# A change to a kernel

A Trainium2 kernel in Tile. Each change is traced through the code before it is run; then its result is given, and at the end why.

## The inputs

From the reference program:

~~~python
D_MODEL = 1024
BATCH = 1
SEQ = 1024
DEPTH = 2
N_MIXERS = 2
N_ATTN_LAYERS = (DEPTH + 1) // 2
N_HGRN_LAYERS = DEPTH // 2
ATTN_HEAD_DIM = 64
ATTN_HEADS = D_MODEL // ATTN_HEAD_DIM
DILATED_PATTERNS = ((128, 1), (512, 4), (2048, 16))
N_GROUPS = len(DILATED_PATTERNS)
ROPE_THETA = 10000.0
HGRN_EXPAND = 128
HGRN_HEADS = D_MODEL // HGRN_EXPAND
HGRN_DK = HGRN_EXPAND
HGRN_DV = D_MODEL // HGRN_HEADS
HGRN_CHUNK = 64
D_FF = 4 * D_MODEL
LN_EPS = 1e-5
RMS_EPS = 1e-6
DEEPNORM_ALPHA = (2 * DEPTH) ** 0.25
DEEPNORM_BETA = (8 * DEPTH) ** -0.25
kernel_name = 'hybrid_dilated_attn_hgrn2_deepnorm'
F32 = jnp.float32
_drawn_inputs = setup_inputs
def setup_inputs(seed: int = 0) -> dict:
    key = jax.random.key(seed)
    ks = jax.random.split(key, 13)
    d_attn_in = N_GROUPS * 3 * ATTN_HEADS * ATTN_HEAD_DIM
    d_attn_out = ATTN_HEADS * ATTN_HEAD_DIM
    d_hgrn_in = 2 * HGRN_HEADS * HGRN_DK + HGRN_HEADS * HGRN_DV
    d_hgrn_out = HGRN_HEADS * HGRN_DV
    nrm = lambda k, shape, scale: jax.random.normal(k, shape, F32) * scale
    return {
        'x': nrm(ks[0], (BATCH, SEQ, D_MODEL), 1.0),
        'attn_w_in': nrm(ks[1], (N_ATTN_LAYERS, D_MODEL, d_attn_in), D_MODEL ** -0.5),
        'attn_w_out': nrm(ks[2], (N_ATTN_LAYERS, d_attn_out, D_MODEL), d_attn_out ** -0.5 * DEEPNORM_BETA),
        'hgrn_w_in': nrm(ks[3], (N_HGRN_LAYERS, D_MODEL, d_hgrn_in), D_MODEL ** -0.5),
        'hgrn_w_out': nrm(ks[4], (N_HGRN_LAYERS, d_hgrn_out, D_MODEL), d_hgrn_out ** -0.5 * DEEPNORM_BETA),
        'hgrn_norm_g': 1.0 + nrm(ks[5], (N_HGRN_LAYERS, d_hgrn_out), 0.02),
        'lb_logits': nrm(ks[6], (DEPTH, HGRN_HEADS * HGRN_DK), 0.1),
        'ln_mix_g': 1.0 + nrm(ks[7], (DEPTH, D_MODEL), 0.02),
        'ln_mix_b': nrm(ks[8], (DEPTH, D_MODEL), 0.02),
        'ln_ffn_g': 1.0 + nrm(ks[9], (DEPTH, D_MODEL), 0.02),
        'ln_ffn_b': nrm(ks[10], (DEPTH, D_MODEL), 0.02),
        'ffn_w_up': nrm(ks[11], (DEPTH, D_MODEL, D_FF), D_MODEL ** -0.5),
        'ffn_w_down': nrm(ks[12], (DEPTH, D_FF, D_MODEL), D_FF ** -0.5 * DEEPNORM_BETA),
    }
def setup_inputs(seed=0):
    import zlib
    import numpy as np
    out = dict(_drawn_inputs(seed))
    spreads = {}
    factors = {'hgrn_norm_g': 60.239, 'lb_logits': 8.0}
    for name, (base, spread) in spreads.items():
        noise = np.random.default_rng([zlib.crc32(name.encode()), seed]).standard_normal(out[name].shape)
        drawn = base * np.exp(spread * noise) if base else spread * noise
        out[name] = __import__('jax').numpy.asarray(drawn.astype(out[name].dtype))
    for name, factor in factors.items():
        out[name] = (out[name] * factor).astype(out[name].dtype)
    return out
~~~

## The kernel

This version passes the check below. Parts that the changes do not touch are left out, as marked.

~~~python
import math
from contextlib import ExitStack
import concourse.bass as bass
import concourse.tile as tile
from concourse import mybir
from concourse.masks import make_identity
from concourse._compat import with_exitstack
F32 = mybir.dt.float32
F32R = mybir.dt.float32r
U8 = mybir.dt.uint8
AF = mybir.ActivationFunctionType
ALU = mybir.AluOpType
AX = mybir.AxisListType
P = 128
D = 1024
S = 1024
NK = D // P
HD = 64
NPAIR = 8
DIL = (1, 4, 16)
GORD = (2, 1, 0)
NG = 3
FF = 4096
NFF = FF // P
ALPHA = 4 ** 0.25
LN_EPS = 1e-5
RMS_EPS = 1e-6
CH = 64
NCH = S // CH
NSLOT = 50
NPRE = 2
PREA = 3
SPILL = (6, 5)
NKA = (6, 6)
EARLY = (2, 0)
NAHEAD = 8
NSTAY = 4
LATE = 2
LATEH = 2
LOADH = 7
SPLITH = 4
LAG = 5
LOADUP = 6
SPLITUP = 3
HOLD = 5
LOADDN = 8
SPLITDN = 2
SPLIT3 = 4
SHIFT = 4
LOADW = 8
SPLITW = 5
UNIT0 = 3
RESIDENT = 2
LOADV = 10
COMBV = 7
SPLITV = 5
LOWV = 3
LEADT = 8
SIZES = (3, 3, 3, 3, 3, 3, 3, 3)
ROPES = {3: ((-5, -3, -3, -1, 1, 2), (2, 4, 4, 5, 7, 8), (9, 11, 11, 12, 14, 15)),
         2: ((-4, -2, -2, -1, 1, 2), (2, 4, 4, 5, 7, 8))}
OFFS = (4, 6, 7, 9, 10, 12)
STATS = (11, 12, 14)
MIX = (18, 19, 19, 21, 22, 23, 24, 24, 25, 25, 26, 26, 27, 27)
TAIL = (ROPES[3], OFFS, STATS, MIX)
TSTEP = 7
@with_exitstack
def trunk_kernel(
    ctx: ExitStack,
    tc: tile.TileContext,
    x: bass.AP,
    xT: bass.AP,
    w_attn: bass.AP,
    w_attn_v: bass.AP,
    w_attn_out: bass.AP,
    w_hgrn: bass.AP,
    w_hgrn_v: bass.AP,
    w_hgrn_out: bass.AP,
    hgrn_g: bass.AP,
    lb_logits: bass.AP,
    ln_mix_g: bass.AP,
    ln_mix_b: bass.AP,
    ln_ffn_g: bass.AP,
    ln_ffn_b: bass.AP,
    w_up: bass.AP,
    w_down: bass.AP,
    cos_t: bass.AP,
    sin_t: bass.AP,
    masks: bass.AP,
    cmask: bass.AP,
    smask: bass.AP,
    bsel: bass.AP,
    out: bass.AP,
):
    nc = tc.nc
    cp = ctx.enter_context(tc.tile_pool(name="cp", bufs=1))
    up = ctx.enter_context(tc.tile_pool(name="up", bufs=NSLOT))
    wp = ctx.enter_context(tc.tile_pool(name="wp", bufs=3))
    sp = ctx.enter_context(tc.tile_pool(name="sp", bufs=4))
    ps = ctx.enter_context(tc.tile_pool(name="ps", bufs=1, space=bass.MemoryType.PSUM))
    dp = ctx.enter_context(tc.tile_pool(name="dp", bufs=1, space=bass.MemoryType.DRAM))
    def U(name, dt=F32):
        return up.tile([P, 1024], dt, name=name, tag="u")
    def bank(tag, name):
        return ps.tile([P, 512], F32, name=name, tag=tag, bufs={"mm": 3, "s": 2, "pt": 2, "o": 1}[tag])
    def small(shape, name, bufs=4, dt=F32):
        return sp.tile(shape, dt, name=name, tag=name, bufs=bufs)
    act = nc.scalar.activation
    class in_order:
        def __init__(self, engines):
            self.engines = engines
        def __enter__(self):
            self.first = len(nc.cur_bb.bb.instructions)
        def __exit__(self, *_):
            before = {}
            for i in list(nc.cur_bb.bb.instructions)[self.first:]:
                if i.engine in self.engines:
                    if i.engine in before:
                        tc.add_manual_dep(i, before[i.engine], mybir.DependencyInfo(
                            mybir.DependencyClass.NoSync, mybir.DependencyReason.DATA), reason="in_order")
                    before[i.engine] = i.name
    nc.scalar.preload_act_table_set("natural_log_exp_and_others")
    ident = cp.tile([P, P], F32, name="ident")
    make_identity(nc, ident)
    eps_ln = cp.tile([P, 1], F32, name="eps_ln")
    nc.gpsimd.memset(eps_ln, LN_EPS)
    eps_rms = cp.tile([P, 1], F32, name="eps_rms")
    nc.gpsimd.memset(eps_rms, RMS_EPS)
    one = cp.tile([P, 1], F32, name="one")
    nc.gpsimd.memset(one, 1.0)
    def split(raw, hi, lo):
        act(hi, raw, AF.Copy)
        nc.vector.tensor_sub(lo, raw, hi.bitcast(F32))
    def w_load(ap, name):
        raw = U(name + "r")
        nc.sync.dma_start(raw, ap)
        hi = U(name + "h", F32R)
        lo = U(name + "l", F32R)
        split(raw, hi, lo)
        return hi, lo
    class XT:
        def __init__(self, name):
            self.hi = [U(name + "h", F32R) for _ in range(NK // 2)]
            self.lo = [U(name + "l", F32R) for _ in range(NK // 2)]
        def h(self, k, c=slice(0, 512)):
            return self.hi[k // 2][:, (k % 2) * 512 + c.start:(k % 2) * 512 + c.stop]
        def l(self, k, c=slice(0, 512)):
            return self.lo[k // 2][:, (k % 2) * 512 + c.start:(k % 2) * 512 + c.stop]
    def new_xT(half, name):
        return XT(name)
    def proj(w, xs):
        wh = w[0].rearrange("p (k c) -> p k c", c=P)
        wl = w[1].rearrange("p (k c) -> p k c", c=P)
        o = bank("mm", "pmm")
        for k in range(NK):
            nc.tensor.matmul(o, wh[:, k], xs.h(k), start=k == 0, stop=False)
            nc.tensor.matmul(o, wh[:, k], xs.l(k), start=False, stop=False)
            nc.tensor.matmul(o, wl[:, k], xs.h(k), start=False, stop=k == NK - 1)
        return o
    def rows(ps_t, a, w, t, dm, ks, start, stop):
        n = len(ks)
        for i, k in enumerate(ks):
            ah, al = a[k]
            wh, wl = w[k][:2]
            c = slice(dm * 512, dm * 512 + 512)
            nc.tensor.matmul(ps_t, ah(t), wh[:, c], start=start and i == 0, stop=False)
            nc.tensor.matmul(ps_t, ah(t), wl[:, c], start=False, stop=False)
            nc.tensor.matmul(ps_t, al(t), wh[:, c], start=False, stop=stop and i == n - 1)
    def bcast_rows(ap, name):
        t = U(name)
        nc.sync.dma_start(t, ap.rearrange("(o d) -> o d", o=1).broadcast_to([P, D]))
        return t
    def ln_math(z, gB, bB, store=None):
# ... lines 174 to 185 left out
        nc.vector.tensor_scalar(w[:, 3:4], w[:, 2:3], 1.5, r, op0=ALU.add, op1=ALU.mult)
        if store is not None:
            for i in range(2):
                c = slice(i * 512, i * 512 + 512)
                nc.vector.scalar_tensor_tensor(z[:, c], z[:, c], w[:, 3:4], bB[:, c], op0=ALU.mult, op1=ALU.add)
                nc.sync.dma_start(store[:, c], z[:, c])
            return
        act(z, z, AF.Copy, scale=w[:, 3:4])
        nc.gpsimd.tensor_add(z, z, bB)
    def z_tr(z):
        out_ = []
        for j in range(2):
            pt = bank("pt", "lnpt")
            for i in range(4):
                k = j * 4 + i
                nc.tensor.transpose(pt[:, i * P:(i + 1) * P], z[:, k * P:(k + 1) * P], ident)
            out_.append(pt)
        return out_
    def put(his, los, src, c, eng=None):
        src = src.rearrange("p (k c) -> p k c", c=P)
        for i in range(2):
            hi = his[i].rearrange("p (k c) -> p k c", c=512)[:, :, c]
            lo = los[i].rearrange("p (k c) -> p k c", c=512)[:, :, c]
            act(hi, src[:, 2 * i:2 * i + 2], AF.Copy)
            (eng or nc.vector).tensor_sub(lo, src[:, 2 * i:2 * i + 2], hi.bitcast(F32))
    def ln_tr(t, z, xs):
        x_ = xs[t // 4]
        c = slice((t % 4) * P, (t % 4) * P + P)
        for j, pt in enumerate(z_tr(z)):
            put(x_.hi[2 * j:2 * j + 2], x_.lo[2 * j:2 * j + 2], pt, c)
    class Fast:
        def __init__(self, name, all4=False):
            self.name, self.all4, self.parts, self.raw, self.seen = name, all4, {}, {}, []
        def tiles(self, n):
            if n not in self.parts:
                self.parts[n] = ([U(f"{self.name}{n}h", F32R) for _ in range(2)],
                                 [U(f"{self.name}{n}l", F32R) for _ in range(2)])
            return self.parts[n]
        def h(self, n, k):
            return self.parts[n][0][k // 2][:, (k % 2) * 512:(k % 2) * 512 + 512]
        def l(self, n, k):
            return self.parts[n][1][k // 2][:, (k % 2) * 512:(k % 2) * 512 + 512]
        def keep(self, n, t):
            if (n, t % 4 // 2) not in self.raw:
                self.raw[n, t % 4 // 2] = U(f"{self.name}{n}r")
            return self.raw[n, t % 4 // 2][:, (t % 2) * 512:(t % 2) * 512 + 512]
        def add(self, t, z):
            half, c = t // 4, slice((t % 4) * P, (t % 4) * P + P)
            first = not self.seen or self.seen[0] == half
            self.seen.append(half)
            v, g = nc.vector, nc.gpsimd
            p0, p1 = z_tr(z)
            def scratch(n):
                return wp.tile([P, 512], F32, name=f"fs{n}", tag="p" if n % 2 else "pts")
            def put_(n, src, eng=None):
                put(*self.tiles(n), src, c, eng)
# ... lines 242 to 248 left out
            if first:
                a, b = ("11", "21") if half == 0 else ("12", "22")
                act(self.keep(a, t), p0, AF.Copy)
                act(self.keep(b, t), p1, AF.Copy)
                return
            t1, t2, t3, t4 = (scratch(n) for n in (1, 2, 3, 4))
            if half == 1:
                w12 = scratch(0)
                act(w12, p0, AF.Copy)
                v.tensor_sub(t3, p1, w12)
                g.tensor_sub(t1, w12, self.keep("11", t))
# ... lines 260 to 273 left out
    def parts_of(src, name):
        t = U(name, F32R)
        split(src, t[:, 0:512], t[:, 512:1024])
        return t
    def attention(pre, hc):
# ... lines 279 to 285 left out
        def block(u, t):
            pr, g = u
            return (g * 3 + t) * NPAIR + pr
        pairs = [[(block(u, 1), block(u, 0)) for u in us] for us in groups]
        ORDA = (2, 1, 6, 7, 4, 5, 3)
        seq = [(gi, i, j) for gi in range(len(groups)) for i in ORDA for j in range(SIZES[gi])]
        L, R = slice(0, 512), slice(512, 1024)
# ... lines 293 to 295 left out
        NV = len(vp)
# ... lines 297 to 299 left out
        xtd = dp.tile([7, 2, P, 2048], F32, name="xtd")
        opT, xr, xc = {}, {}, {}
        def load_x(b, q, cs=(slice(0, 1024),)):
            half, k0 = int(b[1]) - 1, (int(b[0]) - 1) * 2048 + q * 1024
            xr.setdefault(b, []).append(U("x" + b))
            for c in cs:
                nc.sync.dma_start(xr[b][q][:, c], xT[half, :, k0 + c.start:k0 + c.stop])
        def make_T(i):
            g = nc.gpsimd
            if i == 5:
                xr["T1"] = [U("xT1") for _ in range(2)]
# ... lines 311 to 324 left out
            hi = [U("xh", F32R) for _ in range(2)]
            lo = [U("xl", F32R) for _ in range(2)]
            made[i] = hi, lo
            if i in (1, 2):
                for q in range(2):
                    for c in (L, R):
                        split(src[q][:, c], hi[q][:, c], lo[q][:, c])
                        yield
                return
            for q in range(2):
                act(hi[q], src[q], AF.Copy)
            yield
            for q in range(2):
                nc.vector.tensor_sub(lo[q], src[q], hi[q].bitcast(F32))
                yield
        def keep_T(i):
            for n, part in enumerate(made[i]):
                for q in range(2):
                    nc.gpsimd.dma_start(xtd[i - 1, n][:, q * 1024:(q + 1) * 1024], part[q].bitcast(F32))
        def get_T(e, n):
            if e >= len(uses):
                return
            i = uses[e]
            if i in (2, 1)[:RESIDENT]:
                opT[e] = made[i]
                return
            opT.setdefault(e, [None, None])[n] = [U("x" + "hl"[n], F32R) for _ in range(2)]
            for q in range(2):
                nc.sync.dma_start(opT[e][n][q].bitcast(F32), xtd[i - 1, n][:, q * 1024:(q + 1) * 1024])
        raw, H = {}, {}
        def load_w(n):
            if n >= len(seq):
                return
            gi, i, j = seq[n]
            for half in {1: (0,), 2: (0,), 6: (0, 1), 7: (0, 1), 3: (0, 1), 5: (1,), 4: (1,)}[i]:
                if (gi, j, half) not in raw:
                    raw[gi, j, half] = U("w" + "ab"[half])
                    nc.sync.dma_start(raw[gi, j, half], w_attn[pairs[gi][j][half]])
        comb = {}
        def split_w_(n):
# ... lines 365 to 380 left out
            t = H[n] = U("H", F32R)
            act(t[:, L], src, AF.Copy)
            lows[n] = src
        lows = {}
        def low_w(n):
            if n in lows:
                v = nc.vector
                v.tensor_sub(H[n][:, R], lows.pop(n), H[n][:, L].bitcast(F32))
        vraw, vcomb, vH, vlows, vbank, vout = {}, {}, {}, {}, {}, {}
        def load_v(g, k, cs=(slice(0, 1024),)):
            if (g, k) not in vraw:
                vraw[g, k] = U("wv")
            for c in cs:
                nc.sync.dma_start(vraw[g, k][:, c], w_attn_v[g, k][:, c])
# ... lines 395 to 407 left out
        def split_v(u):
            (g, i), k = vp[u // 4], u % 4
            src = {2: lambda: vraw[g, 4 + k][:, L], 1: lambda: vraw[g, k][:, L], 5: lambda: vcomb[g, k][:, L],
                   6: lambda: vcomb[g, k][:, R], 3: lambda: vcomb[g, k][:, L], 7: lambda: vraw[g, k][:, R],
                   4: lambda: vraw[g, 4 + k][:, R]}[i]()
            t = vH[u] = U("H", F32R)
            act(t[:, L], src, AF.Copy)
            vlows[u] = src
        def low_v(u):
            nc.vector.tensor_sub(vH[u][:, R], vlows.pop(u), vH[u][:, L].bitcast(F32))
        def when_v(u):
            return u - u % 4 if u // 4 >= NV - 2 else u
        def values(n, c):
# ... lines 421 to 426 left out
            bs = vbank[side]
            hi, lo = opT[n]
            rowwise = n >= NV - 2
            for q, k in ((c, x) for x in range(4)) if rowwise else ((x, c) for x in range(4)):
# ... lines 431 to 433 left out
                nc.tensor.matmul(o, hi[k // 2][:, xs], w[:, R], start=False, stop=False, skip_group_check=True)
                nc.tensor.matmul(o, lo[k // 2][:, xs], w[:, L], start=False, stop=end and k == 3, skip_group_check=True)
            for q in ((c,) if rowwise else range(4) if c == 3 else ()):
                name, new, add, done = {2: ("c11", 1, 0, 0), 1: ("c11", 0, 1, 1), 5: ("c22", 1, 0, 0), 6: ("c12", 1, 0, 0),
# ... lines 438 to 443 left out
                else:
                    act(d, bs[q], AF.Copy)
                if done:
                    t, ch = {"c11": (q, 0), "c12": (4 + q, 0), "c21": (q, 1), "c22": (4 + q, 1)}[name]
                    nc.gpsimd.dma_start(vda[g, 4 * ch:4 * ch + 4, t * P:(t + 1) * P, :].rearrange("r p c -> p r c"),
                                      d.rearrange("p (r c) -> p r c", c=P))
        def fetch_v(pr, g):
# ... lines 451 to 463 left out
        mask = cp.tile([P, 384], F32, name="mask")
        sel = cp.tile([P, NG * P], F32R, name="bsel")
        frow = U("frow", F32R)
        mdram = dp.tile([NPAIR, NG, 2, 2, S], F32, name="mdram")
        def constants():
            nc.sync.dma_start(cosT, cos_t)
            nc.sync.dma_start(sinT, sin_t)
            nc.sync.dma_start(mask, masks)
        def constants2():
            selw = wp.tile([P, 512], F32, name="selw", tag="p")[:, :NG * P]
            nc.sync.dma_start(selw, bsel)
            nc.gpsimd.tensor_copy(sel, selw)
            nc.gpsimd.memset(frow.bitcast(F32), 0.0)
        def cls(tl, g):
            d = DIL[g]
            return tl if d == 1 else tl.rearrange("p (r n) -> p n r", r=d)
        def nat(ap, g):
            d = DIL[g]
            return ap if d == 1 else ap.rearrange("p (n r) -> p n r", r=d)
        def rope(e, g, nm):
            rot = U("rot")
            for b4 in range(4):
                o = (b4 ^ 1) * 32
                nc.sync.dma_start(rot[b4 * 32:b4 * 32 + 32, :], e[o:o + 32, :])
            qT = U(nm)
            nc.vector.tensor_mul(cls(qT, g), nat(e, g), nat(cosT, g))
            return qT, (lambda: nc.vector.tensor_mul(rot, rot, sinT),
                        lambda: nc.vector.tensor_add(cls(qT, g), cls(qT, g), nat(rot, g)))
        def pieces(pr, g, qT, kT, vn, og, sS):
            st = {"vn": vn}
            def has_prev(b):
                return (g == 0 and b > 0) or (g == 1 and b % 2 == 1)
            def qk(b0):
                sb = [bank("s", "s").rearrange("p (b k) -> p b k", b=2) for _ in range(2)]
# ... lines 498 to 506 left out
                for j in range(2):
# ... lines 508 to 511 left out
                    p = wp.tile([P, 2, 256], F32, name="p", tag="p")
# ... lines 513 to 520 left out
            def ptr(b):
                p = st.pop(("p", b))
                nb = 2 if has_prev(b) else 1
                pt = bank("pt", "ppt")
                for h in range(2):
                    for i in range(nb):
                        nc.tensor.transpose(pt[:, (h * nb + i) * P:(h * nb + i + 1) * P],
                                            p[:, h, i * P:(i + 1) * P], ident)
                pts = wp.tile([P, 512], F32, name="pts", tag="pts")
                act(pts[:, :2 * nb * P], pt[:, :2 * nb * P], AF.Copy)
                st["pt", b] = pts
            def pv(b):
# ... lines 533 to 544 left out
                if b % 4 == 3:
                    hb = b // 4
                    d = DIL[g]
                    if d == 1:
                        act(og[:, hb * 512:(hb + 1) * 512], o, AF.Copy)
                    else:
                        r = d // 2
                        act(og.rearrange("p (n r) -> p r n", r=d)[:, hb * r:(hb + 1) * r, :],
                            o.rearrange("p (r n) -> p r n", r=r), AF.Copy)
            return [
                [lambda: qk(0)],
# ... lines 556 to 561 left out
        def combine_tr(pr, g, sS, ml):
            pt = bank("pt", "mpt")
            nc.tensor.transpose(pt[:32, 0:P], sS.rearrange("p w a b -> p (w a b)"), ident)
            sr = small([32, P], "sr", 2)
            act(sr, pt[:32, 0:P], AF.Copy)
            yield
            md = mdram[pr, g]
# ... lines 569 to 580 left out
        def combine(pr, ml):
            def cv(tl, g):
                d = DIL[g]
                return tl if d == 1 else tl.rearrange("p (r n) -> p n r", r=d)
# ... lines 585 to 602 left out
            fh = wp.tile([P, 512], F32R, name="fh", tag="p")[:16, :NG * P].rearrange("p (g t) -> p g t", t=P)
            fl = wp.tile([P, 512], F32R, name="fl", tag="pts")[:16, :NG * P].rearrange("p (g t) -> p g t", t=P)
            act(fh, l, AF.Copy)
            yield
            v.tensor_sub(fl, l, fh.bitcast(F32))
            yield
            for g in range(NG):
                for i, f in enumerate((fh, fl)):
                    r = 4 * g + 2 * i
                    nc.sync.dma_start(frow[r:r + 2, :].bitcast(F32).rearrange("h (i t) -> h i t", t=P),
# ... lines 613 to 634 left out
        def at(slot, f):
            fill.setdefault(slot, []).append(f)
        ep, acc = {}, {}
        ml, ogs = {}, {}
        def product(n):
# ... lines 640 to 643 left out
            o, w = acc[j], H.pop(n)
            hi, lo = opT[tuse[n]]
            for k in range(4):
                wh, wl = w[:, k * P:(k + 1) * P], w[:, 512 + k * P:512 + (k + 1) * P]
                c = slice(k % 2 * 512, k % 2 * 512 + 512)
                nc.tensor.matmul(o, wh, hi[k // 2][:, c], start=begin and k == 0, stop=False, skip_group_check=True)
                nc.tensor.matmul(o, wh, lo[k // 2][:, c], start=False, stop=False, skip_group_check=True)
                nc.tensor.matmul(o, wl, hi[k // 2][:, c], start=False, stop=end and k == 3, skip_group_check=True)
            v = nc.vector
# ... lines 653 to 657 left out
            if i == 2:
                act(ex[:, L], o, AF.Copy)
            elif i == 1:
                v.tensor_add(ex[:, L], o, ex[:, L])
            elif i == 6:
                act(ex[:, R], o, AF.Copy)
            elif i == 7:
                act(ey[:, R], o, AF.Copy)
            elif i == 4:
                act(ey[:, L], o, AF.Copy)
            elif i == 5:
                v.tensor_add(ey[:, R], o, ey[:, R])
# ... lines 670 to 672 left out
        def unit_work(gi, a, base):
            pr, g = groups[gi][a]
            if pr not in ml:
                ml[pr] = small([16, 2, NG, P], "ml", 1)
                ogs[pr] = [None] * NG
# ... lines 678 to 680 left out
            def rope_of(t):
                if t == 0:
                    vn.append(fetch_v(pr, g))
                res[a, t], adds[t] = rope(ep.pop((gi, a, 0 if t == 1 else 1)), g, "qT" if t == 0 else "kT")
            def begin():
                ogs[pr][g] = U("og")
                p = pieces(pr, g, res.pop((a, 0)), res.pop((a, 1)), vn.pop(), ogs[pr][g], sS)
                for f in p[0]:
                    f()
                work.extend(p[1:])
# ... lines 691 to 720 left out
        next(first)
        for k in range(4):
            next(first)
            split_v(k)
            low_v(k)
        opT[0] = made[2]
        whens = [when_v(u) for u in range(4 * NV)]
        building = {1: make_T(1)}
        next(building[1])
        for u in range(4 * NV):
            n, c = divmod(u, 4)
            e = n + 2
            if c == 0 and e < NV and uses[e] not in uses[:e]:
                building[e] = make_T(uses[e])
                next(building[e])
            e = n + 1
            if e in building:
                next(building[e], None)
                if c == 3:
                    opT[e] = made[uses[e]]
            if c == 1 and uses[n] not in uses[:n] and uses[n] not in (2, 1)[:RESIDENT]:
                keep_T(uses[n])
            e = (u + LEADT) // 4
            if u % 4 == LEADT % 4 and e < NV and uses[e] in uses[:e]:
                get_T(e, 0)
                get_T(e, 1)
            for x in range(u + 4, 4 * NV):
                (g, i), k = vp[x // 4], x % 4
                if whens[x] - LOADV == u and g:
                    if i == 2:
                        load_v(g, 4 + k)
                    elif i == 1:
                        load_v(g, k)
            if u == 4 * NV - 8:
                constants()
            values(n, c)
            for x in range(4, 4 * NV):
                if max(whens[x] - LOWV, 0) == u and whens[x] >= LOWV:
                    low_v(x)
            for x in range(4, 4 * NV):
                if max(whens[x] - COMBV, 0) == u:
                    comb_v(x)
            for x in range(4, 4 * NV):
                if max(whens[x] - SPLITV, 0) == u:
                    split_v(x)
                    if whens[x] < LOWV:
                        low_v(x)
            m = u - (4 * NV - LOADW)
            if m >= 0:
                load_w(m)
            m = u - (4 * NV - SPLITW)
            if m >= 0:
                split_w_(m)
                if m >= 2:
                    low_w(m - 2)
        for e in (NV, NV + 1):
            for h in range(2):
                if e not in opT or opT[e] is not made.get(uses[e]):
                    get_T(e, h)
        for n in range(len(seq)):
            gi, i, j = seq[n]
            load_w(n + LOADW)
            if j == SIZES[gi] - 2:
                get_T(tuse[n] + 2, 0)
            if j == SIZES[gi] - 1:
                get_T(tuse[n] + 2, 1)
            if n == 18:
                constants2()
            if n == 36:
                hc.append(hgrn_consts())
            if n == len(seq) - 2 * PREA - 3:
                early = pre(oN)
            if n >= len(seq) - 2 * PREA - 1:
                next(early, None)
            product(n)
            for f in fill.pop(n, []):
                f()
            low_w(n + SPLITW - 2)
            split_w_(n + SPLITW)
            if i == 4 and j == SIZES[gi] - 1:
                base = n + 1 + 2 * SIZES[gi]
                work = [unit_work(gi, a, base) for a in range(SIZES[gi])]
                for a in range(SIZES[gi]):
                    adds, rope_of, core, stats, mix = work[a]
                    steps = [f for t in range(2) for f in (lambda rope_of=rope_of, t=t: rope_of(t),
                                                           lambda adds=adds, t=t: adds[t][0](),
                                                           lambda adds=adds, t=t: adds[t][1]())]
                    last = gi == len(groups) - 1
                    tb = TAIL if last else (ROPES[SIZES[gi]], OFFS, STATS, MIX)
                    for k, f in zip(tb[0][a], steps):
                        at(base + k, f)
                    for ks, fs in zip(tb[1:], (core, stats, mix)):
                        for k, f in zip(ks, fs):
                            at(base + (TSTEP if last else 7) * a + k, f)
        order.__exit__()
        lists = [fill.get(n, []) for n in range(len(seq), max(fill) + 1)]
        return oN, lists
    class Out:
        def __init__(self, w_dram, name, mixer):
            self.w_dram, self.name, self.mixer = w_dram, name, mixer
            self.w, self.raw, self.xo = {}, {}, [None, None]
        def load_w(self, k):
            raw = U("wor")
            self.w[k] = (U("woh", F32R), U("wol", F32R), raw)
            self.split_w(k, 0)
        def pre_steps(self, oN):
            for k in range(PREA):
                self.load(k, oN, 0)
                raw = U("wor")
                self.w[k] = (None, None, raw)
                nc.sync.dma_start(raw[:, :512], self.w_dram[k][:, :512])
            def steps():
                for k in range(PREA):
                    raw = self.w[k][2]
                    hi, lo = U("woh", F32R), U("wol", F32R)
                    self.w[k] = hi, lo, raw
                    split(raw[:, :512], hi[:, :512], lo[:, :512])
                    yield
                    self.split_k(k, 0)
                    yield
            return steps()
        def split_w(self, k, dm):
            hi, lo, raw = self.w[k]
            c = slice(dm * 512, dm * 512 + 512)
            nc.sync.dma_start(raw[:, c], self.w_dram[k][:, c])
            split(raw[:, c], hi[:, c], lo[:, c])
            if dm == 1:
                self.w[k] = (hi, lo)
        def load(self, k, oN, h):
            if k >= SPILL[self.mixer]:
                self.raw[k] = oN[k]
                return
            self.raw[k] = U("onr")
            c = slice(h * 512, h * 512 + 512)
            nc.sync.dma_start(self.raw[k][:, c], oN[k][:, c])
        def split_k(self, k, h):
            if self.xo[h] is None:
                self.xo[h] = new_xT(h, self.name + "o")
            split(self.raw[k][:, h * 512:(h + 1) * 512], self.xo[h].h(k), self.xo[h].l(k))
        def pre(self, oN):
            for k in range(NPRE):
                self.load(k, oN, 0)
                self.load_w(k)
            for k in range(NPRE):
                self.split_k(k, 0)
    def outproj_ln(pr, oN, fill, resid, gB_ap, bB_ap, keep):
        a = {}
        w = pr.w
        xo = pr.xo
        name = pr.name
        split_k = pr.split_k
        for k in range(NK):
            a[k] = (lambda t, k=k: xo[t // 4].h(k, slice((t % 4) * P, (t % 4) * P + P)),
                    lambda t, k=k: xo[t // 4].l(k, slice((t % 4) * P, (t % 4) * P + P)))
        nka = NKA[pr.mixer]
        for k in range((PREA, NPRE)[pr.mixer], nka):
            pr.load(k, oN, 0)
            pr.load_w(k)
            split_k(k, 0)
        for k in range(nka):
            pr.split_w(k, 1)
        z = []
        def load_z(t):
            while len(z) <= min(t, 7):
                zt = U("z")
                nc.sync.dma_start(zt, resid(len(z)))
                z.append(zt)
        load_z(2)
        parts = {}
        total = max(len(fill), 1)
        count = [0, 0]
        ticks = 3 * nka + 5 * 7
        def tick():
            count[0] += 1
            while fill and count[1] * ticks < count[0] * total:
                for f in fill.pop(0):
                    f()
                count[1] += 1
        def stage_a(tiles, ks):
            os = [bank("mm", "pmm") for _ in tiles]
            for k in ks:
                for (t, dm), o in zip(tiles, os):
                    rows(o, a, w, t, dm, (k,), k == ks[0], k == ks[-1])
                    tick()
            for (t, dm), o in zip(tiles, os):
                c = slice(dm * 512, dm * 512 + 512)
                nc.vector.scalar_tensor_tensor(z[t][:, c], z[t][:, c], ALPHA, o, op0=ALU.mult, op1=ALU.add)
                parts[t, dm] = ks
        ahead = [k for k in range(NK)]
        def ready(k):
            return len(oN) > k and oN[k] is not None
        def second(n):
            for _ in range(n):
                if ahead and ready(ahead[0]):
                    k = ahead.pop(0)
                    pr.load(k, oN, 1)
                    split_k(k, 1)
        ks = list(range(nka))
        stage_a([(0, 0), (1, 0), (2, 0)], ks)
        for n, (t, dm) in enumerate([(0, 1), (1, 1), (2, 1), (3, 0), (3, 1)]):
            load_z(max(t, 1) + 1)
            if n in (1, 3) and len(w) < NK:
                k = len(w)
                pr.load_w(k)
                pr.split_w(k, 1)
            k = len(ks)
            if k < 7 and ready(k) and k < len(w):
                pr.raw[k] = oN[k]
                split_k(k, 0)
                ks = ks + [k]
            stage_a([(t, dm)], ks)
            if n >= EARLY[pr.mixer]:
                second(2)
        while len(w) < NK:
            k = len(w)
            pr.load_w(k)
            pr.split_w(k, 1)
        while fill:
            for f in fill.pop(0):
                f()
        for k in range(len(ks), NK):
            pr.raw[k] = oN[k]
            split_k(k, 0)
        gB = bcast_rows(gB_ap, "gB")
        bB = bcast_rows(bB_ap, "bB")
        second(NK)
        xn = Fast(name + "f")
        def tr(t):
            xn.add(t, z[t])
        def fin(t, dms=(0, 1)):
            load_z(t)
            for dm in dms:
                o = bank("mm", "pmm")
                c = slice(dm * 512, dm * 512 + 512)
                old = parts.get((t, dm), [])
                rows(o, a, w, t, dm, [k for k in range(NK) if k not in old], True, True)
                if old:
                    nc.vector.tensor_add(z[t][:, c], o, z[t][:, c])
                else:
                    nc.vector.scalar_tensor_tensor(z[t][:, c], z[t][:, c], ALPHA, o, op0=ALU.mult, op1=ALU.add)
            if 1 in dms:
                ln_math(z[t], gB, bB)
                nc.sync.dma_start(keep[t * P:(t + 1) * P, :], z[t])
        fin(0)
        fin(4, (0,))
        fin(1)
        fin(4, (1,))
        fin(2)
        fin(5, (0,))
        fin(3)
        tr(0)
        fin(5, (1,))
        tr(1)
        tr(2)
        fin(6, (0,))
        tr(3)
        fin(6, (1,))
        fin(7)
        late = []
        for t in (4, 5, 6, 7):
            late += [None] * LATE + [lambda t=t: tr(t)]
        return xn, late
    def ffn(li, xf, late, res, gB_ap, bB_ap, last, pre=None):
        hd = hds[li]
        SRC = ("A11", "A12", "S4", "A22", "S1", "S2", "S3")
        NB = ("11", "21", "22", "T4", "T1", "T2", "T3")
        NP = NFF // 2
        v, g = nc.vector, nc.gpsimd
        L, R = slice(0, 512), slice(512, 1024)
        seq = [(p, i) for p in range(NAHEAD) for i in (1, 2)]
        seq += [(p, i) for p in range(NAHEAD) for i in (6, 5, 7, 4, 3)]
        seq += [(p, i) for p in range(NAHEAD, NP) for i in (1, 6, 2, 7, 5, 4, 3)]
        raw, comb, H = {}, {}, {}
        st = [{} for _ in range(NP)]
        def key(p, half, i):
            return p, half, p < NAHEAD and i < 3
        def load_up(n):
            if n >= len(seq):
                return
            p, i = seq[n]
            if i == 6 and NSTAY <= p < NAHEAD:
                t = st[p]["a"] = U("upa")
                nc.sync.dma_start(t[:, L], p1d[li, p])
                nc.sync.dma_start(t[:, R], hd[0, p])
            for half in (0,) if i < 3 else (0, 1):
                k = key(p, half, i)
                if k not in raw:
                    raw[k] = U("w" + "ab"[half])
                    nc.sync.dma_start(raw[k], w_up[li, p + half * NP])
        def split_up(n):
            if n >= len(seq):
                return
            p, i = seq[n]
            wa = raw[key(p, 0, i)]
            a11, a12 = wa[:, L], wa[:, R]
            if i < 3:
                high_up(p, i, (a11, a12)[i - 1])
                return
            wb = raw[key(p, 1, i)]
            a21, a22 = wb[:, L], wb[:, R]
            if i in (6, 7):
                c1 = wp.tile([P, 512], F32, name="wc1", tag="p")
                c2 = wp.tile([P, 512], F32, name="wc2", tag="pts")
                if i == 6:
                    v.tensor_add(c1, a21, a22)
                    v.tensor_sub(c2, c1, a11)
                    comb[p] = {5: c1, 6: c2}
                else:
                    v.tensor_sub(c1, a11, a21)
                    v.tensor_sub(c2, a12, comb[p][6])
                    comb[p].update({7: c1, 3: c2})
            high_up(p, i, a22 if i == 4 else comb[p][i])
        def high_up(p, i, src):
            t = H[p, i] = U("H", F32R)
            act(t[:, L], src, AF.Copy)
            lows.append((t, src))
        lows = []
        def low_up():
            while lows:
                t, src = lows.pop(0)
                v.tensor_sub(t[:, R], src, t[:, L].bitcast(F32))
        def pair_tile(p, name):
            if name not in st[p]:
                st[p][name] = U("up" + name)
            return st[p][name][:, L], st[p][name][:, R]
        def acc(p, i):
            n = "A" if i < 3 else "B" if i in (6, 7) else "D" if i == 4 else "C"
            if n not in st[p]:
                even = ("mm", "mm", "mm")
                odd = ("s", "s", "o")
                tags = odd if p % 2 else even
                st[p][n] = bank("mm" if p < NAHEAD and n == "A" else tags["ABCD".index(n) % 3], "pup")
            return st[p][n]
        def store(p, n, ap):
            nc.sync.dma_start(hd[SRC.index(n), p], ap)
        def square(p, n, c):
            act(c, c, AF.Relu)
            act(c, c, AF.Square)
            if n:
                store(p, n, c)
        def product_up(n):
# ... lines 1062 to 1070 left out
            if i == 1:
                act(p1, o, AF.Copy)
                if NSTAY <= p < NAHEAD:
                    nc.sync.dma_start(p1d[li, p], p1)
# ... lines 1075 to 1104 left out
        def sum_up(n):
            for f, o_, a_, b_, p, name in [sums.pop(0) for _ in range(min(n, len(sums)))]:
                f(o_, a_, b_)
                store(p, name, o_)
        ORD = (1, 6, 7, 5, 4, 2)
        PASS = ((0, 1), (2,), (3,))
# ... lines 1111 to 1113 left out
        def held(n, j):
            if (n, j // 2) not in hold:
                hold[n, j // 2] = U("hold")
            return hold[n, j // 2][:, (j % 2) * 512:(j % 2) * 512 + 512]
# ... lines 1118 to 1149 left out
        def split_down(n):
            if n >= len(steps):
                return
            if n in ops:
                return
            first = len(nc.cur_bb.bb.instructions)
            split_step(n)
            if n - HOLD in begun:
                for i in list(nc.cur_bb.bb.instructions)[first:]:
                    tc.add_manual_dep(i, begun[n - HOLD], mybir.DependencyInfo(
                        mybir.DependencyClass.NoSync, mybir.DependencyReason.DATA), reason="hold")
        def split_step(n):
            i, j, qs = steps[n]
            t, r = rows_.pop(n)
            if i == 3:
                S_ = wp.tile([P, 512], F32R, name="d3s", tag="pts")
                split(t, S_[:, 0:256], S_[:, 256:512])
                if r is not None:
                    keepT[j] = parts_of(r, "dT3")
                ops[n] = S_[:, 0:256], S_[:, 256:512], keepT[j]
# ... lines 1170 to 1173 left out
            S_ = parts_of(t, "dS")
# ... lines 1175 to 1192 left out
        def product_down(n):
# ... lines 1194 to 1200 left out
            begin, end = j == 0 and i in (1, 5, 6, 2), j == NP - 1 and i in (1, 2, 3, 4)
            for n_, q in enumerate(qs):
                h, l = sh[:, n_ * P:(n_ + 1) * P], sl[:, n_ * P:(n_ + 1) * P]
                nc.tensor.matmul(o[q], h, T_[:, L], start=begin, stop=False, skip_group_check=True)
                if n not in begun:
                    begun[n] = list(nc.cur_bb.bb.instructions)[-1].name
                nc.tensor.matmul(o[q], h, T_[:, R], start=False, stop=False, skip_group_check=True)
                nc.tensor.matmul(o[q], l, T_[:, L], start=False, stop=end, skip_group_check=True)
        z, sb, norm, todo = {}, {}, {}, []
        def piece(n, q):
            if (n, q // 2) not in sb:
                sb[n, q // 2] = U("sb" + n)
            return sb[n, q // 2][:, (q % 2) * 512:(q % 2) * 512 + 512]
        def residual(q0):
            for t in range(q0, q0 + 4):
                z[t] = U("z")
                nc.sync.dma_start(z[t], res[t * P:(t + 1) * P, :])
        def mix(t, c, other):
            v.scalar_tensor_tensor(z[t][:, c], z[t][:, c], ALPHA, other, op0=ALU.mult, op1=ALU.add)
        def plus(t, c, o):
            v.tensor_add(z[t][:, c], o, z[t][:, c])
        xn = None if last else Fast(f"f{li}n", True)
        def tr(t):
            xn.add(t ^ 4, z[t])
        def norm_of(t):
            if last:
                ln_math(z[t], norm["g"], norm["b"], out[t * P:(t + 1) * P, :])
                return
            ln_math(z[t], norm["g"], norm["b"])
            nc.sync.dma_start(x3d[t * P:(t + 1) * P, :], z[t])
        step = lambda: next(pre, None)
        def after(n):
# ... lines 1233 to 1241 left out
            if j == NP - 1:
                if i == 1:
                    for q in range(4):
                        act(piece("p1", q), x_[q], AF.Copy)
                elif i == 6:
                    for q in range(4):
# ... lines 1248 to 1262 left out
                elif i == 2:
                    for q in range(4):
                        plus(q, L, y_[q])
                    if not last:
                        for q in (4, 5):
                            todo.extend([None, None, lambda q=q: tr(q), None, None])
# ... lines 1269 to 1279 left out
                elif qs == PASS[1]:
                    plus(qs[0], R, x_[qs[0]])
                    todo.extend([None, lambda: norm_of(2)])
                    if not last:
                        todo.extend([None, step, None, step])
                else:
# ... lines 1286 to 1330 left out
        late = []
        if not last:
            for _ in pre:
                pass
# ... lines 1335 to 1337 left out
    def hgrn_consts():
        lg = cp.tile([P, 2, 8], F32, name="lg")
        nc.sync.dma_start(lg, lb_logits)
        cc = {}
        def c8(name):
            cc[name] = cp.tile([P, 8], F32, name="hc_" + name)
            return cc[name]
# ... lines 1345 to 1347 left out
        e = cp.tile([P, 2, 8], F32, name="hc_e")
# ... lines 1349 to 1361 left out
        def safe_ln(src, name):
            t = c8(name)
            v.tensor_scalar(t, src, 1e-18, None, op0=ALU.max)
            act(t, t, AF.Ln)
            return t
        def cut(t, src, name):
            m = c8(name)
            v.tensor_scalar(m, src, 0.0, None, op0=ALU.is_gt)
            v.tensor_mul(t, t, m)
            v.tensor_scalar(m, m, -1.0, 1e30, op0=ALU.add, op1=ALU.mult)
            v.tensor_add(t, t, m)
        A = safe_ln(lb, "A")
        cut(A, lb, "Am")
        C = safe_ln(oml, "C")
# ... lines 1376 to 1386 left out
        CA = c8("CA")
        v.tensor_sub(CA, C, A)
        g = cp.tile([P, 8], F32, name="hg")
        nc.sync.dma_start(g, hgrn_g)
        cm = cp.tile([P, 512], U8, name="cm")
        cmf = wp.tile([P, 512], F32, name="cmf", tag="p")
# ... lines 1393 to 1395 left out
    class HgrnW:
        def __init__(self):
            self.raw, self.H, self.comb = {}, {}, {}
        def load_v(self, ch, k2):
            t = self.raw[ch, k2] = U("wvr")
            nc.sync.dma_start(t.rearrange("p (k c) -> p k c", c=512),
                              w_hgrn_v[2 * k2:2 * k2 + 2, :, ch * 512:ch * 512 + 512].rearrange("k p c -> p k c"))
        def split_v(self, ch, k):
            r = (k % 2) * 512
            self.H["v", ch, k] = parts_of(self.raw[ch, k // 2][:, r:r + 512], "wv")
        def v_steps(self, ch):
            for n in range(10):
                if n % 2 == 0 and n < 8:
                    self.load_v(ch, n // 2)
                if n >= 2:
                    self.split_v(ch, n - 2)
                yield
        def load(self, i, p):
            f, q = w_hgrn[8 + p], w_hgrn[p]
            L, R = slice(0, 512), slice(512, 1024)
            g = nc.gpsimd
            if i == 2:
                a = self.raw["A", p] = U("wa")
                nc.sync.dma_start(a, f)
                y = self.raw["Y", p] = U("wy")
                nc.sync.dma_start(y[:, L], q[:, L])
                nc.sync.dma_start(y[:, R], f[:, L])
                g.dma_start(y[:, L], q[:, R], accum_op=ALU.add)
                g.dma_start(y[:, R], q[:, L], accum_op=ALU.add)
            elif i == 5:
                y, z = self.raw["Y", p], U("wz")
                self.raw["Z", p] = z
                nc.sync.dma_start(z, f)
                g.dma_start(z[:, R], f[:, L], accum_op=ALU.add)
                for c in (L, R):
                    g.dma_start(z[:, c], y[:, L], accum_op=ALU.add)
            elif i == 7:
                t = self.raw["4", p] = U("w4")
                nc.sync.dma_start(t[:, L], q[:, R])
        def split(self, i, p):
            name, half = {2: ("A", 1), 1: ("A", 0), 5: ("Y", 0), 7: ("Y", 1), 6: ("Z", 0), 3: ("Z", 1), 4: ("4", 0)}[i]
            src = self.raw[name, p][:, half * 512:half * 512 + 512]
            if i in (1, 7, 3):
                t = self.H[i, p] = U("H", F32R)
                hi, lo = t[:, 0:512], t[:, 512:1024]
                act(hi, src, AF.Copy, scale=-1.0)
                nc.vector.scalar_tensor_tensor(lo, src, -1.0, hi.bitcast(F32), op0=ALU.mult, op1=ALU.subtract)
            else:
                if i in (2, 5, 6, 4, 99):
                    t = self.H[i, p] = U("H", F32R)
                    hi, lo = t[:, 0:512], t[:, 512:1024]
                    act(hi, src, AF.Copy)
                    nc.gpsimd.tensor_sub(lo, src, hi.bitcast(F32))
                else:
                    self.H[i, p] = parts_of(src, "H")
    def hgrn(xf, late, consts, pre, hw):
        A, C, CA, gT, cm = consts
        v = nc.vector
        L, R = slice(0, 512), slice(512, 1024)
        aTt = U("aT")
        nc.gpsimd.memset(aTt, 0.0)
        aTs = [aTt[:, 0:512], aTt[:, 512:1024]]
        sm = U("smask")
        nc.sync.dma_start(sm, smask)
        def head_pieces(hd, kd, kd2, qd, dec, oN):
            st = {}
            def values():
                st["vn"] = U("vn")
                nc.sync.dma_start(st["vn"].rearrange("p (t c) -> p t c", c=P), vd[hd])
            def trans(src, name):
                d = U(name)
                for j in range(2):
                    pt = bank("pt", "hpt")
                    for i in range(4):
                        b = j * 4 + i
                        nc.tensor.transpose(pt[:, i * P:(i + 1) * P], src[:, b * P:(b + 1) * P], ident)
                    act(d[:, j * 512:(j + 1) * 512], pt, AF.Copy)
                st[name] = d
            def amat(j):
                s = bank("s", "as")
                for i in range(4):
                    t = j * 4 + i
                    nc.tensor.matmul(s[:, i * P:(i + 1) * P], kd[:, t * P:(t + 1) * P], qd[:, t * P:(t + 1) * P],
                                     start=True, stop=True, skip_group_check=True)
                nc.vector.copy_predicated(aTs[j], cm, s)
# ... lines 1481 to 1498 left out
            def state(c):
                return st["S"][c // 8][:, (c % 8) * P:(c % 8 + 1) * P]
            def omat(j):
# ... lines 1502 to 1512 left out
                sq = wp.tile([P, 512], F32, name="sq", tag="p")
# ... lines 1514 to 1523 left out
                on = wp.tile([P, 512], F32, name="on", tag="pts")
# ... lines 1525 to 1550 left out
        def gates_f(p, zt, cur, c):
            z = zt[:, c]
            if "b" not in cur:
                cur.update(b=U("a1"), kd=U("ls"), kd2=zt, dec=small([P, NCH], "dec", 3))
            a1, ls = cur["b"][:, c], cur["kd"][:, c]
# ... lines 1556 to 1574 left out
        def gates_q(p, qt, cur, c):
            q = qt[:, c]
            if "qd" not in cur:
                cur.update(qd=qt, a3=U("a3"))
            a3 = cur["a3"][:, c]
            act(a3, q, AF.Abs)
            act(a3, a3, AF.Exp, scale=-1.0)
            act(a3, a3, AF.Ln, bias=one)
            v.scalar_tensor_tensor(a3, q, 0.0, a3, op0=ALU.min, op1=ALU.subtract)
            v.tensor_add(a3, a3, cur["b"][:, c])
            act(a3, a3, AF.Exp)
            v.tensor_mul(q, q, a3)
# ... lines 1587 to 1591 left out
        NB = ("11", "21", "22", "T4", "T1", "T2", "T3")
        F, Q, B, cur, vt = {}, {}, {}, {}, {}
        events = {}
        def value_rows(ch, h, q, s_):
# ... lines 1596 to 1604 left out
            if s_:
# ... lines 1606 to 1608 left out
                dst = vt[0][:, (q % 2) * 512:(q % 2) * 512 + 512]
                act(dst, o, AF.Copy)
                nc.sync.dma_start(vd[4 * ch:4 * ch + 4, :, t, :].rearrange("h p c -> p h c"),
                                  dst.rearrange("p (h c) -> p h c", c=P))
        def product(i, p):
# ... lines 1614 to 1623 left out
            if i == 2:
                F[p] = U("ze")
                act(F[p][:, R], o, AF.Copy)
            elif i == 1:
                v.tensor_sub(F[p][:, R], F[p][:, R], o)
            elif i == 5:
                Q[p] = U("qe")
                act(Q[p][:, L], o, AF.Copy)
            elif i == 3:
                act(F[p][:, L], o, AF.Copy, scale=-1.0)
            elif i == 6:
                v.tensor_sub(F[p][:, L], F[p][:, L], o)
            elif i == 7:
                v.tensor_add(Q[p][:, L], o, Q[p][:, L])
            else:
                act(Q[p][:, R], o, AF.Copy)
        def at(n, f):
            events.setdefault(n, []).append(f)
        vsteps = {0: hw.v_steps(0), 16: hw.v_steps(1)}
        steps = None
        for n, job in enumerate(plan):
            if n in vsteps:
                steps = vsteps[n]
# ... lines 1647 to 1678 left out
            if n + SPLITH < len(plan) and len(plan[n + SPLITH]) == 2:
                hw.split(*plan[n + SPLITH])
        assert not late
        last = max(events)
        return oN, [events.get(n, []) for n in range(len(plan), last + 1)]
    ond = dp.tile([2, NK, P, S], F32, name="ond")
    vd = dp.tile([8, P, NK, P], F32, name="vd")
    vda = dp.tile([NG, NPAIR, S, P], F32, name="vda")
    hds = [dp.tile([7, NFF // 2, P, 512], F32, name=f"hd{i}") for i in range(2)]
    p1d = dp.tile([2, NAHEAD, P, 512], F32, name="p1d")
    x1d = dp.tile([S, D], F32, name="x1d")
    x3d = dp.tile([S, D], F32, name="x3d")
    x5d = dp.tile([S, D], F32, name="x5d")
    pr = Out(w_attn_out, "a", 0)
# ... lines 1693 to 1699 left out
    pr = Out(w_hgrn_out, "h", 1)
# ... lines 1701 to 1704 left out
def _constants():
# ... lines 1706 to 1721 left out
    cmask = np.tile(cm, (1, 4))
# ... lines 1723 to 1731 left out
    def cols(w):
        n = w.shape[-1] // P
        return w.reshape(NK, P, n, P).transpose(2, 1, 0, 3).reshape(n, P, NK * P)
# ... lines 1735 to 1756 left out
def kernel(**inputs):
# ... lines 1758 to 1764 left out
    args = [nc.dram_tensor(k, v.shape, _mybir.dt.from_np(v.dtype), kind="ExternalInput").ap()
            for k, v in arrays.items()]
    o = nc.dram_tensor("out_0_dram", (S, D), F32, kind="ExternalOutput").ap()
# ... lines 1768 to 1772 left out
~~~

## The check

Each version is built for the chip and then run in the instruction-level simulator with its race detector on. The run must end, and the outputs must be finite and agree with the reference within bounds. A version can fail by a data race, a semaphore race, a deadlock, NaN or inf, wrong values, a read of memory that it has not written, or a refusal by the build. The simulator fills memory that was never written with NaN and refuses most reads of bytes that still belong to an earlier tile. Tile gives a tile its slot at its first write; tiles of one tag take their slots in the order in which the code first writes them, while other ready work may be reordered; a deadlock over slots is found when the kernel is built.

## Change 1, to the kernel above

~~~diff
--- before.py
+++ after.py
@@ -29,10 +29,12 @@
 NCH = S // CH
 NSLOT = 50
 NPRE = 2
+POOLW = (0, 0)
 PREA = 3
 SPILL = (6, 5)
 NKA = (6, 6)
 EARLY = (2, 0)
+EXTRA = ([(4, 0), (4, 1)], [])
 NAHEAD = 8
 NSTAY = 4
 LATE = 2
@@ -843,7 +845,8 @@
             hi, lo, raw = self.w[k]
             c = slice(dm * 512, dm * 512 + 512)
             nc.sync.dma_start(raw[:, c], self.w_dram[k][:, c])
-            split(raw[:, c], hi[:, c], lo[:, c])
+            act(hi[:, c], raw[:, c], AF.Copy)
+            (nc.gpsimd if POOLW[self.mixer] else nc.vector).tensor_sub(lo[:, c], raw[:, c], hi[:, c].bitcast(F32))
             if dm == 1:
                 self.w[k] = (hi, lo)
         def load(self, k, oN, h):
@@ -889,7 +892,8 @@
         parts = {}
         total = max(len(fill), 1)
         count = [0, 0]
-        ticks = 3 * nka + 5 * 7
+        extra = EXTRA[pr.mixer]
+        ticks = 3 * nka + (5 + len(extra)) * 7
         def tick():
             count[0] += 1
             while fill and count[1] * ticks < count[0] * total:
@@ -917,7 +921,7 @@
                     split_k(k, 1)
         ks = list(range(nka))
         stage_a([(0, 0), (1, 0), (2, 0)], ks)
-        for n, (t, dm) in enumerate([(0, 1), (1, 1), (2, 1), (3, 0), (3, 1)]):
+        for n, (t, dm) in enumerate([(0, 1), (1, 1), (2, 1), (3, 0), (3, 1)] + extra):
             load_z(max(t, 1) + 1)
             if n in (1, 3) and len(w) < NK:
                 k = len(w)
~~~

### Trace

1. The hunks, in order.
   - Constants: `POOLW = (0, 0)` is added, and `EXTRA = ([(4, 0), (4, 1)], [])`.
   - `Out.split_w`: `split` is opened into `act` plus a `tensor_sub` whose engine depends on `POOLW`. It touches `raw`, `hi`, `lo` (tag "u").
   - `ticks`: becomes `3 * nka + (5 + len(extra)) * 7`, the pace of `fill`.
   - The single-tile loop in `outproj_ln`: gains (4,0) and (4,1) for mixer 0. It touches `xo[1]`, `z[4]`, `z[5]`, `w`, bank tag "mm" and `parts`.

2. Does `split_w` compute anything different? `POOLW[self.mixer]` is 0 for both mixers, so the subtraction stays on `nc.vector`. The operands are those of `split`: `lo = raw - hi.bitcast(F32)`, all in SBUF. The instructions are identical, so this hunk is neutral.

3. Mixer 1: `extra` is `[]`, `ticks` is 18+35 = 53 as before, and the loop list is unchanged. Nothing moves there.

4. Mixer 0: `ticks` = 18 + 7*7 = 67, formerly 53. Length of `fill`: `seq` has 8*7*3 = 168 entries. `work` is scheduled when i == 4 and j == 2, at n = 21*gi + 14, so base = 21*gi + 21. For gi = 7 the base is 168 and the last slot is 168 + 14 + 27 = 209. The lists run from 168 to 209, so `total` = 42.

5. When do the `oN` entries exist? With gi = 5 the last mix slot is 126+14+27 = 167, inside the main loop. That agrees with `NKA` = 6, since k = 3..5 are consumed at once by `pr.load(k, oN, 0)`. With gi = 6 the last mix slot is 147+41 = 188, list index 20. The grouping lines and the assignment into `oN` are left out, but `SIZES` of three with `NG` = 3 and the agreement with `NKA` fit one pair per group. So `oN[6]` is set by pop 21 at the latest.

6. Pop 21 needs 20*67 < count*42, so count = 32. The opening `stage_a` ticks 3*6 = 18 times. Then n=0 ends at 24, n=1 at 30, n=2 at 36. Tick 32 falls within n=2, so `ready(6)` holds at n=3.

7. Run the loop for `w` and `ks`. At n=1 `len(w)` is 6, so w[6] is loaded and fully split. At n=3 w[7] follows. Also at n=3, `k = len(ks)` is 6, `k < 7`, `ready(6)` holds and `k < len(w)`. So `split_k(k, 0)` runs and `ks` becomes [0..6]. The zero in that call means only `xo[0]` gets column block 6. n=3 ends at tick 43, n=4 at 50.

8. What does the new n=5, (4, 0), read? `rows` calls `a[k][0](4)`, that is `xo[4 // 4].h(k, slice(0,128))` on `xo[1]`, for every k in `ks`. Who writes `xo[1]`? Only `second`, through `split_k(k, 1)`. It runs after `stage_a`, and only where `n >= EARLY[0]` = 2:
   - after n=2: k = 0, 1
   - after n=3: k = 2, 3
   - after n=4: k = 4, 5

   Those six are covered, and Tile orders their reads after the writes.

9. Block 6 is not covered. At n=5 `ahead[0]` is 6, and its `split_k(6, 1)` is traced only after this `stage_a`. `h(6)` is `hi[3][:, 0:128]` and `l(6)` is `lo[3][:, 0:128]` of `xo[1]`. Neither tile has any earlier writer, since blocks 6 and 7 alone share index 3. The matmuls for k = 6 therefore read tiles nobody has written. Dependencies follow traced order, so the later split becomes a write after this read and cannot supply it.

10. Could an earlier or later `oN[6]` avoid this? If it is set in any earlier mix step, `ks` grows sooner and the same read occurs. Avoiding it needs `oN[6]` to be missing still at the `ready` test of n=5, at about tick 50. By tick 50 pops have reached about 32 of 42, well beyond index 20. The old list stopped at (3,1), so tiles 4 and up were only read in `fin`, after `second(NK)`.

11. Remaining places. (4,1) at n=6 would read block 6 after `second(2)` following n=5, so it is covered. `load_z(5)` gives z[4] and z[5] before use, and `parts[4, dm]` is consumed by `fin(4, ...)`, whose remaining k are just 7. Ticks end at 64 of 67, and the residue is drained by `while fill`. The "mm" banks are used one per call out of three. z[5] and the slower fill raise slot pressure on the 50 "u" slots; that total cannot be formed with `combine` and `pieces` partly left out.

12. Ranking: the unwritten read of `xo[1]` block 6 at n=5 follows from program order on every schedule. A slot deadlock is only possible. The forecast is a read of never-written memory, with the risk that the build reports the slotless tile in another form.

Verdict before the run: it reads memory that it has not written, or goes out of bounds (chance of passing: 6 in 100).

### Result

The version read memory that it had not written, or went out of bounds.

~~~text
RuntimeError: Attempt to read data for sbuf tensor aoh_9823 (id: 1345) accessed memory that's potentially conflicting with
  - aol_8797 (line 105, id: 1225)
~~~

## Trying a fix

Step 9 found it: `aoh_9823` (id 1345) is likely `hi[3]` of `xo[1]`, still unwritten; its bytes may still be `aol_8797`'s (line 105, id 1225). Tiles from 4 up must take only blocks that have left `ahead`; `fin` adds the rest, so no write moves.

~~~diff
--- before.py
+++ after.py
@@ -933,5 +933,5 @@
                 split_k(k, 0)
                 ks = ks + [k]
-            stage_a([(t, dm)], ks)
+            stage_a([(t, dm)], [k for k in ks if t < 4 or k not in ahead])
             if n >= EARLY[pr.mixer]:
                 second(2)
~~~

Product (4, 0) now takes blocks 0 to 5, whose splits into `xo[1]` are traced earlier; (4, 1) takes 0 to 6. `parts` records each list, so `fin` adds exactly the missing blocks. The order of first writes in the code stays as it was, and ticks end at 63 of 67. A remaining risk is slot pressure from the early `z[5]` and block 6, or a tighter schedule in left-out mixing code; the failing build reached the simulator, which makes that less likely. Chance of passing: 88 in 100.

The patched version passed the check.

The run confirms that the reads stop and that the change's slot demand builds; the patched version was not run on a chip. The patch cures the fault. It gives up block 6 in the early product (4, 0), which `fin` now adds, and keeps the rest of the change. The index `hi[3]` is likely, not shown. Calling `second` before `stage_a` for t of 4 and up would be another way to split that block in time; it was not run.

## Why change 1 failed

A product may read a tile's bytes only after a write to them that is traced earlier; the rule comes from the check's stated terms, the order from the code. Before the change the loop stopped at (3, 1), so second-half tiles were read only in `fin`, after `second(NK)`.

The result on a chip would be expected to be wrong too (not run): foreign bytes would enter the sum, and `fin` would skip k = 6 as done.

The trace in hindsight. Steps 7 to 9 decided it, and they hold. One detail of step 11 is loose, without effect on the verdict: `load_z(5)` at n=5 adds only z[5], since `load_z(max(t, 1) + 1)` with t = 3 had already loaded z[4] at n=3. Recounted: 67 ticks, 42 lists, pop 21 at tick 32 (1340 < 1344), n=2 ending at 36, six blocks split by `second` before n=5.

Step 5 rests on left-out grouping lines and on the assignment into `oN`; step 10 limits that dependence, as an earlier `oN[6]` gives the same read. The slot doubt of step 11 is settled for the build: the patched version keeps both added products and the early z[5], and it builds. In it the ticks end at 63, and `fin` adds blocks 6 and 7 for (4, 0) and block 7 for (4, 1).

To carry over. When a loop over first-half tiles is extended to tiles of the other half, check that every k in the shared list was also split for that half before the product, not just for the half the list was built from.
